# A change to a kernel

A Trainium2 kernel in Tile. Each change is traced through the code before it is run; then its result is given, and at the end why.

## The inputs

From the reference program:

~~~python
D_MODEL = 2048
BATCH = 1
SEQ = 256
DEPTH = 2
N_EVEN = (DEPTH + 1) // 2
N_ODD = DEPTH // 2
D_FF = 256 * ((8 * D_MODEL + 3 * 256 - 1) // (3 * 256))
A_WIDTH = D_MODEL
A_CHUNK = 128
A_GROUP = 128
A_HEADS = A_WIDTH // A_GROUP
B_HEAD_DIM = 64
B_WIDTH = D_MODEL
B_HEADS = B_WIDTH // B_HEAD_DIM
B_GROUPS = 4
B_HPG = B_HEADS // B_GROUPS
B_STATE = 128
B_CONV = 4
B_CHUNK = 128
B_CONV_CH = B_WIDTH + 2 * B_GROUPS * B_STATE
AB_IN = 2 * A_WIDTH + B_WIDTH + B_CONV_CH + B_HEADS
AB_MIX = A_WIDTH + B_WIDTH
ATT_HEAD_DIM = 128
N_ATT_HEADS = D_MODEL // ATT_HEAD_DIM
D_HEADS = N_ATT_HEADS // 4
C_HEADS = N_ATT_HEADS - D_HEADS
C_WIDTH = C_HEADS * ATT_HEAD_DIM
D_WIDTH = D_HEADS * ATT_HEAD_DIM
CD_IN = 3 * (C_WIDTH + D_WIDTH)
CD_MIX = C_WIDTH + D_WIDTH
C_QBLOCK = 128
MOBA_BLOCK = 256
MOBA_TOPK = 3
MOBA_QSUB = 32
kernel_name = "hybrid_gmlp_ssd_stickbreak_moba_block"
~~~

The reference program's inputs, by name, type and shape:

~~~text
x: float32 [1, 256, 2048]
c: float32 [1, 2048]
norm_mix_g: float32 [2, 2048]
norm_ffn_g: float32 [2, 2048]
ada_w: float32 [2, 2048, 12288]
ada_b: float32 [2, 12288]
ffn_w_gate: float32 [2, 2048, 5632]
ffn_w_up: float32 [2, 2048, 5632]
ffn_w_down: float32 [2, 5632, 2048]
ab_w_in: float32 [1, 2048, 9248]
ab_w_out: float32 [1, 4096, 2048]
gm_ln_g: float32 [1, 2048]
gm_ln_b: float32 [1, 2048]
gm_w_s: float32 [1, 16, 128, 128]
gm_b_s: float32 [1, 16, 128]
ssd_conv_w: float32 [1, 4, 3072]
ssd_conv_b: float32 [1, 3072]
ssd_dt_bias: float32 [1, 32]
ssd_a_log: float32 [1, 32]
ssd_d: float32 [1, 32]
ssd_norm_g: float32 [1, 2048]
cd_w_in: float32 [1, 2048, 6144]
cd_w_out: float32 [1, 2048, 2048]
moba_q_norm_g: float32 [1, 128]
moba_k_norm_g: float32 [1, 128]
~~~

## The kernel

This version passes the check below. Parts that the changes do not touch are left out, as marked.

~~~python
from collections import deque
from contextlib import ExitStack
import concourse.bass as bass
import concourse.tile as tile
from concourse import mybir
from concourse._compat import with_exitstack
F32 = mybir.dt.float32
F32R = mybir.dt.float32r
AF = mybir.ActivationFunctionType
OP = mybir.AluOpType
AX = mybir.AxisListType
PSUM = bass.MemoryType.PSUM
P = 128
S = 256
D = 2048
KT = D // P
# ... lines 17 to 24 left out
GROUPS = ((0, 4), (4, 5), (9, 7))
FGROUPS = ((0, 8), (8, 8))
FPAIRS = 6
W_AHEAD = 4000
LAGS = (2, 4, 6)
W_BUFS = 4
A_BUFS = 3
FIRST_A = (7, 8, 9)
# ... lines 33 to 39 stand in the diff
ORDER = ("x4", "v0", "x5", "v1", "x0", "v2", "x1", "v3", "x2", "z0", "x3", "z1", "z2", "z3")
LN_AT = 9
GM_AT = (9, 11, 12, 13)
SSD_AT = (12, 14, 16, 18)
@with_exitstack
def trunk(ctx: ExitStack, tc: tile.TileContext, x, c, norm_mix_g, norm_ffn_g, ada_w, ada_b,
          ffn_w_gate, ffn_w_up, ffn_w_down, ab_w_in, ab_w_out, gm_ln_g, gm_ln_b, gm_w_s, gm_b_s,
# ... lines 47 to 49 left out
    V, A, G, T = nc.vector, nc.scalar, nc.gpsimd, nc.tensor
    cst = ctx.enter_context(tc.tile_pool(name="cst", bufs=1))
    res = ctx.enter_context(tc.tile_pool(name="res", bufs=1))
    hp = ctx.enter_context(tc.tile_pool(name="hp", bufs=1))
    dram = ctx.enter_context(tc.tile_pool(name="dram", bufs=1, space=bass.MemoryType.DRAM))
    stg = ctx.enter_context(tc.tile_pool(name="stg", bufs=3))
    adp = ctx.enter_context(tc.tile_pool(name="adp", bufs=3))
    blk = ctx.enter_context(tc.tile_pool(name="blk", bufs=14))
    tmp = ctx.enter_context(tc.tile_pool(name="tmp", bufs=6))
# ... lines 59 to 66 left out
    def t2(dt=F32):
        return tmp.tile([P, 512], dt, tag="t2", name="t2", bufs=6)
    def t1(dt=F32):
        return tmp.tile([P, S], dt, tag="t1", name="t1", bufs=6)
    def small(n, name):
        return tmp.tile([P, 8], F32, tag="sm", name=name, bufs=6)[:, 0:n]
    def pm():
        return psM.tile([P, 512], F32, tag="m", name="pm")
    ident = cst.tile([P, P], F32, name="ident")
    G.memset(ident, 0.0)
    G.affine_select(out=ident, in_=ident, compare_op=OP.not_equal, fill=1.0, base=0,
                    pattern=[[-1, P]], channel_multiplier=1)
    ones = cst.tile([P, P], F32, name="ones")
    G.memset(ones, 1.0)
    both_rows = t1()
    rows1, rows2 = both_rows[:, 0:P], both_rows[:, P:S]
    more_rows = t1()
    rows3, rows4 = more_rows[:, 0:P], more_rows[:, P:S]
    for r in (rows1, rows2, rows4):
        G.memset(r, 0.0)
    crow = t1()[:, 0:P]
# ... lines 88 to 98 stand in the diff
    eps6 = cst.tile([P, 1], F32, name="eps6")
    G.memset(eps6, 1e-6)
    eps5 = cst.tile([P, 1], F32, name="eps5")
    G.memset(eps5, 1e-5)
    identR = cst.tile([HB, HB], F32R, name="identR")
    V.tensor_copy(identR, ident[0:HB, 0:HB])
    def rowview(ap):
        return ap.rearrange("l (k p) -> (l k) p", p=P)
    def small_loads():
        for dst, src in ((rows2[0:96, :], ssd_conv_w[0].rearrange("j (k p) -> (j k) p", p=P)),
                         (rows2[96:120, :], ssd_conv_b[0].rearrange("(k p) -> k p", p=P)),
                         (rows4[0:96, :], ada_b[1].rearrange("(k p) -> k p", p=P)),
# ... lines 111 to 117 left out
            nc.sync.dma_start(dst, src)
            yield
    def to_cols(rows, name):
        ps = pm()
        T.transpose(ps[:, 0:P], rows, ident)
        t = cst.tile([P, P], F32, name=name)
# ... lines 124 to 130 stand in the diff
        T.matmul(o, ah, bl, start=False, stop=False, skip_group_check=True)
        T.matmul(o, al, bh, start=False, stop=last, skip_group_check=True)
    def mm(o, a, b, first=True, last=True):
        return T.matmul(o, a, b, start=first, stop=last, skip_group_check=True)
    ct, sel = {}, {}
    with tc.high_priority(offset=100000):
        silu_c = A.activation(crow[0:KT, :], crow[0:KT, :], AF.Silu)
        psc = pm()
        T.transpose(psc[:, 0:KT], crow[0:KT, :], ident[0:KT, 0:KT])
        ct[1] = cst.tile([P, KT], F32, name="ct1")
        V.tensor_copy(ct[1], psc[:, 0:KT])
    def more_cols():
        for nr, t in crows:
            n = KT * nr
            csil = t1()[0:n, 0:P].rearrange("g (r b) -> g r b", b=nr)
            for b in range(nr):
                last = A.activation(csil[:, :, b], t[0:n, 0:P // nr], AF.Silu)
            psc = pm()
            T.transpose(psc[:, 0:n], csil.rearrange("g r b -> g (r b)"), ident[0:n, 0:n])
            ct[nr] = cst.tile([P, n], F32, name="ct%d" % nr)
            V.tensor_copy(ct[nr], psc[:, 0:n])
            sel[nr] = cst.tile([P, nr], F32, name="sel%d" % nr)
# ... lines 153 to 155 left out
    adab = [None, None]
    mod = [[cst.tile([P, KT], F32, name="mod%d_%d" % (l, i)) for i in range(6)] for l in range(2)]
    have = set()
    def ada_unit(layer, base, stride, width, dst, nr=2):
        side = 2 if nr == 1 else 1
        wide = side * width
        nk = max(1, 1024 // wide)
        row = ada_w.shape[2]
        acc = adp.tile([P, 1024], F32, tag="acc", name="acc", bufs=2)[:, 0:wide]
# ... lines 165 to 172 left out
        def end():
# ... lines 174 to 187 left out
        for g0 in range(0, KT * nr, nk):
            raw = (bt() if nr == 1 and g0 not in FIRST_A else
                   adp.tile([P, 1024], F32, tag="araw", name="araw", bufs=A_BUFS))
# ... lines 191 to 202 left out
    first_mod = []
    gate_rows = {}
    def gate_to_rows(layer, sec):
        ps = pm()
# ... lines 207 to 212 left out
    def queue_sec(layer, sec, n=1):
        bg.append(ada_unit(layer, sec * D, 1024, 1024, [(sec + i // 2, 8 * (i % 2)) for i in range(2 * n)], 2 * n))
    def group_unit(layer, sh, k0, kg, nr=2):
        return ada_unit(layer, sh * D + k0 * P, D, kg * P, [(sh, k0), (sh + 1, k0)], nr)
    def modcol(layer, sec, kt):
        return mod[layer][sec][:, kt:kt + 1]
# ... lines 219 to 223 left out
    pace, npace = [], [0]
# ... lines 225 to 240 left out
    def pump():
# ... lines 242 to 250 left out
        while rate[1] >= 1.0:
            rate[1] -= 1.0
            if not step():
                rate[1] = 0.0
        take(lag[0])
    def need(layer, sec, kt):
        while (layer, sec, kt) not in have and (landed or bg):
            if landed:
# ... lines 259 to 278 stand in the diff
        i = 0
        while i < len(ks):
            n = 2 if i + 1 < len(ks) and ks[i + 1][0] == ks[i][0] + 1 else 1
            yield ks[i:i + n]
            i += n
    later = deque()
    dense_mm = [None]
    behind = [None]
    def run_later():
        while later:
# ... lines 289 to 293 left out
    def dense_ws(w, c0, ks, ahead=W_AHEAD):
        acc = psA.tile([P, 1024], F32, tag="acc", name="accps").rearrange("p (n t) -> p n t", n=4)
        done = 0
        for run in slabs(ks):
            run_prep()
            hi, lo = wslab(w, run[0][0], len(run), c0, 512, ahead)
            ops = []
            for i, (_, (bh, bl)) in enumerate(run):
                done += 1
                ops += [(hi[:, i, :], bh, done == 1, False), (hi[:, i, :], bl, False, False),
                        (lo[:, i, :], bh, False, done == len(ks))]
            if done <= 2:
                order = [(n, o) for i in (0, 2, 1) for n in range(4) for o in ops[i:i + 1]] \
                    + [(n, o) for n in range(4) for o in ops[3:]]
            else:
                order = [(n, o) for i in range(0, len(ops), 3) for n in range(4) for o in ops[i:i + 3]]
            for n, (a, b, first, final) in order:
                dense_mm[0] = T.matmul(acc[:, n, :], a[:, n * P:(n + 1) * P], b, start=first and n % 2 == 0,
                                       stop=final, skip_group_check=True)
            if done >= min(DEFER, len(ks)):
                run_later()
# ... lines 315 to 325 stand in the diff
            full = psA.tile([P, 1024], F32, tag="acc", name="accps").rearrange("p (n t) -> p n t", n=2)
# ... lines 327 to 333 stand in the diff
            begin = head and pi == 0
            made = []
            for j, run in enumerate(part):
                if not begin:
                    run_prep()
                made.append((run, *(ready.popleft() if ready else wslab(w, run[0][0], len(run), c0, 512, ahead))))
# ... lines 340 to 346 stand in the diff
                order = [(n, j, o) for j, o in enumerate(ops) for n in range(2)]
# ... lines 348 to 367 stand in the diff
        for j in range(2):
            ps = pm()
            for i in range(2):
                for cc in range(2):
                    n = 2 * j + i
                    transpose(ps[:, i * S + cc * P:i * S + (cc + 1) * P], src[:, cc, n * P:(n + 1) * P])
            use(j, ps.rearrange("p (n t) -> p n t", n=2))
    def hslot(k):
        return (hp.tile([P, S], F32R, tag="h%d" % k, name="h%d" % k),
                hp.tile([P, S], F32R, tag="l%d" % k, name="l%d" % k))
    def split(dst, src):
        A.activation(dst[0], src, AF.Copy)
        V.tensor_tensor(dst[1], src, dst[0].bitcast(F32), op=OP.subtract)
    xr = res.tile([P, 2, D], F32, name="xr")
    def rstd_of(sqs, scale):
        ps = pm()
# ... lines 384 to 389 left out
    class Ssq:
# ... lines 391 to 393 left out
        def add(self, t):
            if self.i == 0:
                A.activation(self.acc, t, AF.Square)
            else:
                sq = t1()
                A.activation(sq, t, AF.Square)
                V.tensor_tensor(self.acc, self.acc, sq, op=OP.add)
            self.i += 1
        def rstd(self):
            ps = pm()
            for cc in range(2):
                mm(ps[:, cc:cc + 1], self.acc[:, cc * P:(cc + 1) * P], ones[:, 0:1], first=(cc == 0))
            r = cst.tile([P, 2], F32, name="rby")
            A.activation(r, ps[:, 0:2], AF.Sqrt, bias=eps6, scale=1.0 / D)
            V.reciprocal(r, r)
            return r
# ... lines 410 to 425 stand in the diff
        return g
    xs = []
    fdst = []
    def grouped(blocks, groups, layer, sh, make, finish, rates, lags, heads=None, early=0):
        hs = []
        def begin(gi):
            k0, kg = groups[gi]
            if first_mod and gi == 0 and layer == 0 and sh == 0:
                return
            need(layer, sh, k0 + kg - 1)
            if not (early and gi):
                new_pace(QUIET if sh else 0)
            hs.extend(make(k0, kg))
        for gi, (k0, kg) in enumerate(groups):
            if not (early and gi):
                begin(gi)
            last = gi == len(groups) - 1
            rate[0], lag[0] = rates[gi], lags[gi]
            ks = [(k, hs[k]) for k in range(k0, k0 + kg)] if hs else []
            for i, (dense, w, c0, dst) in enumerate(blocks):
# ... lines 446 to 448 left out
                if not ks:
                    acc = opening(w, c0, kg)
                    hs.extend(hm)
                    ks = list(enumerate(hs))
                else:
                    acc = dense(w, c0, ks, ahead=300 if gi == 0 and sh == 0 else W_AHEAD, **args)
                if dst is None:
                    if gi == 0:
                        fdst.append(tb())
                    dst = fdst[i]
                with tc.high_priority(offset=600):
                    if gi == 0:
                        A.activation(dst, acc, AF.Copy)
                    else:
                        V.tensor_tensor(dst, acc, dst, op=OP.add)
                if last:
                    finish(i)
                if gi == 0 and sh == 0 and i == 10:
                    later_cols()
            if early:
                while preps:
                    run_prep()
        return hs
    with tc.high_priority(offset=50000):
        xtok = [xr[:, i // 2, (i % 2) * 1024:(i % 2 + 1) * 1024] for i in range(4)]
        for i in range(4):
            nc.sync.dma_start(xtok[i], x[0, (i // 2) * P:(i // 2 + 1) * P, (i % 2) * 1024:(i % 2 + 1) * 1024])
# ... lines 476 to 483 stand in the diff
        for i in range(8):
            junk = t2()
            with tc.issue_after(silu_c.ins):
                A.activation(junk, xtok[i // 2][:, 512 * (i % 2):512 * (i % 2 + 1)], AF.Square,
                             accum_out=half[:, i:i + 1])
        silus = more_cols()
        V.tensor_reduce(var0, half.rearrange("p (c i) -> p c i", c=2), axis=AX.X, op=OP.add)
        r0 = small(2, "rs")
        with tc.issue_after(silus.ins):
            A.activation(r0, var0, AF.Sqrt, bias=eps6, scale=1.0 / D)
        V.reciprocal(r0, r0)
        diag = t2()[:, 0:S]
        for cc in range(2):
            V.tensor_scalar(diag[:, cc * P:(cc + 1) * P], ident, r0[:, cc:cc + 1], None, op0=OP.mult)
        for k in range(0, KT, 2):
            ps = pm()
            for j in range(2):
                for cc in range(2):
                    src = xtok[2 * cc + (k + j) // 8][:, ((k + j) % 8) * P:((k + j) % 8 + 1) * P]
                    o = j * S + cc * P
                    last = mm(ps[:, o:o + P], src, diag[:, cc * P:(cc + 1) * P], first=(j == 0 and cc == 0))
            for j in range(2):
                xs.append(hp.tile([P, S], F32, tag="l%d" % (k + j), name="xs%d" % (k + j)))
                A.activation(xs[-1], ps[:, j * S:(j + 1) * S], AF.Copy)
        adab[0] = to_cols(rows3, "adab0")
        mixg = adab[0][:, 96:128]
        pre = cst.tile([P, GROUPS[0][1]], F32, name="pre")
        V.scalar_tensor_tensor(pre, adab[0][:, KT:KT + GROUPS[0][1]], 1.0, mixg[:, 0:GROUPS[0][1]],
                               op0=OP.add, op1=OP.mult)
        with tc.issue_after(last.ins):
            psw = pm()
            for t in firsts[10:]:
                mm(psw, ident, t)
        take()
    def opening(w, c0, n):
        new_pace()
        last = {}
        def run(eng, f):
            with (tc.issue_after(last[eng]) if eng in last else ExitStack()):
                i = f()
            last[eng] = i.ins
# ... lines 525 to 531 stand in the diff
                wlast[0] = nc.sync.dma_start(raw[k], w[k * P:(k + 1) * P, c0:c0 + 512])
        def high(k):
            hi[k] = stg.tile([P, 1024], F32R, tag="hi", name="hi", bufs=3)[:, 0:512]
            run("A", lambda: A.activation(hi[k], raw[k], AF.Copy))
# ... lines 536 to 558 stand in the diff
                for c in range(4):
                    run("T", lambda: mm(acc[:, c, :], a[:, c * P:(c + 1) * P], b, first=k == 0 and i == 0 and c % 2 == 0,
                                        last=k == n - 1 and i == 2))
        with tc.high_priority(offset=50000):
            for k in range(n):
# ... lines 564 to 587 stand in the diff
        for k in range(n):
            pump()
        hm.extend(h[k] for k in range(n))
        return acc
    cols = {}
    def later_cols():
        with tc.issue_after(dense_mm[0].ins):
            cols[1] = to_cols(rows1, "cols1")
            cols[2] = to_cols(rows2, "cols2")
            adab[1] = to_cols(rows4, "adab1")
    w_in0 = ab_w_in[0]
    ssd = ctx.enter_context(tc.tile_pool(name="ssd", bufs=1))
# ... lines 600 to 604 left out
    parts0 = {"x": [(dense_ws, w_in0, XBC0 + 512 * i, xb[i]) for i in range(6)],
              "v": [(dense_as, w_in0, D + 512 * b, vt[b]) for b in range(4)],
              "z": [(dense_ws, w_in0, Z0 + 512 * g, zb[g]) for g in range(4)]}
    blocks0 = [parts0[o[0]][int(o[1])] for o in ORDER]
    def xtile(t):
# ... lines 610 to 618 stand in the diff
    dtk = st([P, 2, 2, HB], "dtk")
    atk = st([P, 2, HB], "atk")
    dte = st([P, HB], "dte")
    ath = st([HB, S], "ath", F32R)
    atl = st([HB, S], "atl", F32R)
    dcol = st([P, KT], "dcol")
    hb = st([P, 3, HB], "hb")
    def ssd_dt():
        wdt = t2().rearrange("p (k n) -> p k n", k=KT)
        with tc.issue_after(wlast[0].ins):
            nc.sync.dma_start(wdt, w_in0[:, DT0:DT0 + HB].rearrange("(k p) n -> p k n", p=P))
        wdh = t2(F32R).rearrange("p (k n) -> p k n", k=KT)
        made = A.activation(wdh, wdt, AF.Copy)
        wdl = t2(F32R).rearrange("p (k n) -> p k n", k=KT)
        V.tensor_tensor(wdl, wdt, wdh.bitcast(F32), op=OP.subtract)
# ... lines 634 to 641 left out
        for cc in range(2):
# ... lines 643 to 649 left out
        A.activation(de, de, AF.Exp, scale=-1.0)
        V.tensor_scalar(ds, de, 2.0, None, op0=OP.add)
        V.reciprocal(ds, ds)
        V.tensor_tensor(ds, ds, de, op=OP.mult)
        V.tensor_tensor(dq, ds, ds, op=OP.mult)
# ... lines 655 to 658 left out
        V.tensor_tensor(dp, dp, ds, op=OP.mult)
# ... lines 660 to 670 left out
        for cc in range(2):
# ... lines 672 to 678 left out
    def conv(t):
        s = xtile(t)
        y = t1()
        A.activation(y, s, AF.Identity, bias=cols[2][:, 96 + t:97 + t], scale=cols[2][:, 72 + t:73 + t])
        for j in (2, 1, 0):
            d = 3 - j
            V.scalar_tensor_tensor(y[:, d:S], s[:, 0:S - d], cols[2][:, j * 24 + t:j * 24 + t + 1], y[:, d:S],
                                   op0=OP.mult, op1=OP.add)
        A.activation(s, y, AF.Silu)
    def ssd_group(g):
        bT, cT = xtile(16 + g), xtile(20 + g)
        ps = pm()
        for cc in range(2):
            cs = slice(cc * P, (cc + 1) * P)
            mm(ps[:, cs], bT[:, cs], cT[:, cs], first=(cc == 0))
        T.transpose(ps[:, S:S + P], bT[:, 0:P], ident)
        cbm = tmp.tile([P, 2, P], F32, tag="cbm", name="cbm", bufs=2)
        V.tensor_tensor(cbm, ps[:, 0:S].rearrange("p (c t) -> p c t", c=2),
                        triu[:, None, :].to_broadcast([P, 2, P]), op=OP.mult)
        btok = tmp.tile([P, P], F32, tag="btok", name="btok", bufs=1)
        A.activation(btok, ps[:, S:S + P], AF.Copy)
        xc = []
        for cc in range(2):
            ps = pm()
            for j in range(4):
                T.transpose(ps[:, j * P:(j + 1) * P], xtile(4 * g + j)[:, cc * P:(cc + 1) * P], ident)
            psv = ps.rearrange("p (h e) -> p h e", h=8)
            t = tmp.tile([P, 512], F32, tag="xc", name="xc", bufs=3)
            V.tensor_tensor(t.rearrange("p (h e) -> p h e", h=8), psv,
                            dtk[:, 0, cc, 8 * g:8 * g + 8, None].to_broadcast([P, 8, 64]), op=OP.mult)
            xc.append(t)
# ... lines 710 to 713 left out
        ps = pm()
# ... lines 715 to 717 left out
        for j in range(4):
# ... lines 719 to 726 left out
            for i in range(2):
                for cc in range(2):
                    cs = slice(i * S + cc * P, i * S + (cc + 1) * P)
                    A.activation(m[:, cs], bc[:, cs], AF.Relu, bias=atk[:, cc, 2 * kt + i:2 * kt + i + 1],
                                 scale=-1.0)
# ... lines 732 to 746 left out
    sums = st([P, 2, 4], "sums")
# ... lines 748 to 752 left out
        V.tensor_reduce(nmu, sums, axis=AX.X, op=OP.add)
# ... lines 754 to 759 left out
        V.tensor_reduce(rv, sqs, axis=AX.X, op=OP.add)
        A.activation(rv, rv, AF.Sqrt, bias=eps5, scale=1.0 / D)
# ... lines 762 to 767 left out
        for cc in range(2):
# ... lines 769 to 776 left out
        ps = pm()
# ... lines 778 to 797 left out
        V.tensor_tensor(zb[g], xb[g], zb[g], op=OP.mult)
# ... lines 799 to 825 left out
    for l, sec, n in ((0, 5, 1), (1, 0, 2), (1, 2, 1), (1, 3, 2), (1, 5, 1)):
# ... lines 827 to 830 left out
    ksm = [(k, hm[k]) for k in range(KT)]
    rate[0] = RATE
    for b in range(4):
        acc = dense_ws(w_in0, 512 * b, ksm)
        finish0(14 + b)
        with tc.high_priority(offset=600):
            A.activation(acc, acc, AF.Gelu_apprx_tanh)
            for h in range(4):
                V.tensor_tensor(mix(b, h), acc[:, h, :].rearrange("p (c t) -> p c t", c=2), mix(b, h), op=OP.mult)
    w_out0 = ab_w_out[0]
    def gate_tile(layer, sec, b):
        need(layer, sec, KT - 1)
# ... lines 843 to 849 stand in the diff
            xc = xr[:, cc, c0:c0 + 512]
            if scale is None:
                V.tensor_tensor(y[:, cc, :], acc[cc], g, op=OP.mult)
            else:
# ... lines 854 to 860 stand in the diff
                add(1)
# ... lines 862 to 869 stand in the diff
        else:
            for cc in range(2):
                V.scalar_tensor_tensor(y[:, cc, :], acc[:, cc, :], scale[:, cc:cc + 1], g, op0=OP.mult, op1=OP.mult)
        xc = xr[:, :, c0:c0 + 512]
        V.tensor_tensor(xc, y, xc, op=OP.add)
        for cc in range(2):
            if store:
                nc.sync.dma_start(out[0, cc * P:(cc + 1) * P, c0:c0 + 512], xr[:, cc, c0:c0 + 512])
            if stats is not None:
                stats.add(cc, b)
    class Stats:
        def __init__(self, name):
            self.part = cst.tile([P, 2, 4], F32, name="part" + name)
            self.r = cst.tile([P, 2], F32, name="rstd" + name)
            self.eps = cst.tile([P, 2], F32, name="eps" + name)
        def add(self, cc, b):
            junk = t2()
            c = slice(cc, cc + 1)
            sq = A.activation(junk, xr[:, cc, 512 * b:512 * (b + 1)], AF.Square, accum_out=self.part[:, cc, b:b + 1])
            if b == 2:
                e = self.eps[:, c]
                V.tensor_reduce(e, self.part[:, cc, 0:3], axis=AX.X, op=OP.add)
                V.tensor_scalar(e, e, 1.0 / D, 1e-6, op0=OP.mult, op1=OP.add)
                if cc == 1:
                    with tc.issue_after(sq.ins):
                        A.activation(small(1, "warm"), eps6, AF.Sqrt)
            if b == 3:
                self.sqrt = A.activation(self.r[:, c], self.part[:, cc, 3:4], AF.Sqrt, bias=self.eps[:, c],
                                         scale=1.0 / D).ins
        def end(self, cc):
            c = slice(cc, cc + 1)
            V.reciprocal(self.r[:, c], self.r[:, c])
# ... lines 902 to 912 stand in the diff
            if c * 4 >= len(self.hs) or (c, cc) in self.xn:
                return None
            t = self.xn[(c, cc)] = t2()
            src, r = xr[:, cc, 512 * c:512 * (c + 1)], self.stats.r[:, cc:cc + 1]
            if c:
                return A.activation(t, src, AF.Copy, scale=r).ins
            for i in (0, S):
                if on_dve:
                    last = V.tensor_scalar(t[:, i:i + S], src[:, i:i + S], r, None, op0=OP.mult)
                else:
                    last = A.activation(t[:, i:i + S], src[:, i:i + S], AF.Copy, scale=r)
            return last.ins
        def high(self, k, ps, dst):
            return A.activation(self.hs[k][0][:, dst], ps, AF.Identity, bias=modcol(self.layer, self.sh, k),
                                scale=self.gs[k]).ins
        def value(self, k, ps, t):
            return V.tensor_scalar(t, ps, self.gs[k], modcol(self.layer, self.sh, k), op0=OP.mult, op1=OP.add).ins
        def low(self, k, t, dst):
            h, l = self.hs[k]
            return V.tensor_tensor(l[:, dst], t, h[:, dst].bitcast(F32), op=OP.subtract).ins
        def head(self, cc):
            dst = slice(cc * P, (cc + 1) * P)
            with tc.high_priority(offset=600):
                if cc == 0:
# ... lines 937 to 953 stand in the diff
                with tc.issue_after(act):
                    if cc == 0:
                        self.stats.add(1, 3)
                        act = self.stats.sqrt
                    else:
                        act = self.scale(1, 1)
                for k in range(4):
                    t = t1()[:, 0:P]
                    with tc.issue_after(dve):
                        self.value(k, ps[k], t)
                        dve = self.low(k, t, dst)
                        if (cc, k) == (0, 2):
                            self.stats.end(1)
                self.last = act, dve
                if cc:
                    pace[:] = [self.last] * 4
        def pair(self, j, paced):
            c = j // 2
            with tc.high_priority(offset=600), ExitStack() as behind:
                behind.enter_context(tc.issue_after(dense_mm[0].ins))
                if paced:
                    for i in self.last:
                        behind.enter_context(tc.issue_after(i))
                ps = pm()
                for i in range(2):
# ... lines 979 to 991 stand in the diff
                    pace.extend([self.last] * 2)
        def queue(self, j0, n, paced=True):
            for j in range(j0, j0 + n):
                preps.append(lambda j=j: self.pair(j, paced))
    ya = []
    for k in range(KT):
        h = hslot(k)
        split([t.rearrange("p (c t) -> p c t", c=2) for t in h], mix(k // 4, k % 4))
        ya.append(h)
    for b in range(4):
        g = gate_tile(0, 2, b)
        acc = dense_as(w_out0, 512 * b, [(k, ya[k]) for k in range(KT)])
        finish0(18 + b)
        with tc.high_priority(offset=600):
            residual(acc, g, b)
    rby = ssqy.rstd()
    yb = []
    for k in range(KT):
        z = zb[k // 4][:, k % 4, :]
        h = hslot(k)
        A.activation(h[0], z, AF.Copy, scale=cols[1][:, 64 + k:65 + k])
        V.scalar_tensor_tensor(h[1], z, cols[1][:, 64 + k:65 + k], h[0].bitcast(F32), op0=OP.mult, op1=OP.subtract)
        yb.append(h)
# ... lines 1015 to 1024 stand in the diff
        new_pace(QUIET)
        n = Norm(stats, layer, sh, gcols, g0)
        with tc.high_priority(offset=600):
            n.slots(0, KT)
        n.queue(2, 6)
        return n
    def ffn_split(sg, f, a):
# ... lines 1032 to 1034 left out
        later.append(lambda: flip(sg, use))
        for n in range(4):
            a.append((f + n, (ah[:, n, :], al[:, n, :])))
    def ffn_in(layer, hf, f0, nb, a, head=None):
        ks = [(k, hf[k]) for k in range(KT)]
        for b in range(nb):
            c0 = (f0 + 4 * b) * P
            acc = dense_as(ffn_w_gate[layer], c0, ks, head=head if b == 0 else None)
# ... lines 1043 to 1045 left out
            acc = dense_as(ffn_w_up[layer], c0, ks)
            with tc.high_priority(offset=600):
                V.tensor_tensor(sg, acc, sg, op=OP.mult)
                ffn_split(sg, f0 + 4 * b, a)
    def ffn_out(layer, a, stats=None, store=False, then=None):
# ... lines 1051 to 1060 stand in the diff
            hs = normf.slots(k0, kg)
        if k0:
            preps.append(lambda: [normf.scale(k0 // 4, cc) for cc in range(2)])
        normf.queue(k0 // 2 if k0 else 2, kg // 2 if k0 else kg // 2 - 2, not k0)
        return hs
    a = []
    fblocks = []
    for b in range(FPAIRS):
        fblocks.append((dense_as, ffn_w_gate[0], 512 * b, None))
        fblocks.append((dense_as, ffn_w_up[0], 512 * b, None))
    def finishf(i):
        t = fdst[i]
        with tc.high_priority(offset=600):
# ... lines 1074 to 1084 left out
    stats = Stats("m1")
    ffn_out(0, a, stats, then=(cd_w_in[0], VD0))
    w_in1, w_out1 = cd_w_in[0], cd_w_out[0]
# ... lines 1088 to 1101 left out
    def v_block(c0, head=None):
        acc = dense_as(w_in1, c0, ks1, head=head)
        t = bt().rearrange("p (c n) -> p c n", c=2)
        with tc.high_priority(offset=600):
# ... lines 1106 to 1109 left out
    for c0, gcol in ((QD0, 80), (KD0, 81)):
        acc = dense_ws(w_in1, c0, ks1)
        t = b4()
        with tc.high_priority(offset=600):
# ... lines 1114 to 1128 left out
        ps = pm()
# ... lines 1130 to 1143 left out
        ps = pm()
# ... lines 1145 to 1148 left out
        ps = pm()
# ... lines 1150 to 1155 left out
    for g in range(3):
        acc = dense_ws(w_in1, QC0 + 512 * g, ks1)
        qT = b4()
        with tc.high_priority(offset=600):
            A.activation(qT, acc, AF.Copy, scale=SCALE)
        acc = dense_ws(w_in1, KC0 + 512 * g, ks1)
        kT = b4()
        with tc.high_priority(offset=600):
            A.activation(kT, acc, AF.Copy)
        ws = []
        for h in range(4):
# ... lines 1167 to 1184 left out
            ws.append(w)
        vc = v_block(VC0 + 512 * g)
        for h, w in enumerate(ws):
            po = pm()
            mm(po[:, 0:S], vc[:, 0, h * P:(h + 1) * P], w[:, 0:S], last=False)
            mm(po[:, P:S], vc[:, 1, h * P:(h + 1) * P], w[:, S:384], first=False)
            y_out(4 * g + h, po[:, 0:S])
    def ypair(k):
        yh, yl = ys[k // 4]
        return yh[:, k % 4, :], yl[:, k % 4, :]
    korder = list(range(12, 16)) + list(range(12))
# ... lines 1196 to 1205 stand in the diff
    ffn_in(1, norm2.hs, 0, 6, a, norm2.head)
    ffn_out(1, a)
    a = []
    ffn_in(1, norm2.hs, 24, 5, a)
    ffn_out(1, a, None, True)
_INS = ["x", "c", "norm_mix_g", "norm_ffn_g", "ada_w", "ada_b", "ffn_w_gate", "ffn_w_up", "ffn_w_down",
# ... lines 1212 to 1214 left out
def kernel(**inputs):
# ... lines 1216 to 1220 left out
    for name in _INS:
        a = _np.ascontiguousarray(inputs[name])
        arrays[f"in_{name}"] = a
        args.append(nc.dram_tensor(f"in_{name}", a.shape, mybir.dt.from_np(a.dtype), kind="ExternalInput").ap())
    args.append(nc.dram_tensor("out_0", (1, S, D), F32, kind="ExternalOutput").ap())
# ... lines 1226 to 1229 left out
~~~

## The check

Each version is built for the chip and then run in the instruction-level simulator with its race detector on. The run must end, and the outputs must be finite and agree with the reference within bounds. A version can fail by a data race, a semaphore race, a deadlock, NaN or inf, wrong values, a read of memory that it has not written, or a refusal by the build. The simulator fills memory that was never written with NaN and refuses most reads of bytes that still belong to an earlier tile. Tile gives a tile its slot at its first write; tiles of one tag take their slots in the order in which the code first writes them, while other ready work may be reordered; a deadlock over slots is found when the kernel is built.

## Change 1, to the kernel above

~~~diff
--- before.py
+++ after.py
@@ -33,7 +33,7 @@
 SMALLS_AT = 4
 QUIET = 8
 RATES = (1.3, 0.92, 0.0)
-RATE = 0.7
+RATE = 0.75
 F_RATES = (0.8, 0.62)
 R_F1 = 0.5
 DEFER = 6
@@ -88,11 +88,10 @@
     crows = [(2, t1()[:, 0:P]), (4, t1()[:, 0:P])]
     with tc.high_priority(offset=100000):
         nc.sync.dma_start(crow[0:KT, :], c[0].rearrange("(g p) -> g p", p=P))
-    def first_rows():
         for nr, t in crows:
-            nc.sync.dma_start(t[0:KT * nr, 0:P // nr], c[0].rearrange("(g r) -> g r", r=P // nr))
-        nc.sync.dma_start(rows3[0:96, :], ada_b[0].rearrange("(k p) -> k p", p=P))
-        nc.sync.dma_start(rows3[96:128, :], norm_mix_g.rearrange("l (k p) -> (l k) p", p=P))
+            nc.scalar.dma_start(t[0:KT * nr, 0:P // nr], c[0].rearrange("(g r) -> g r", r=P // nr))
+    first_rows = {8: lambda: nc.sync.dma_start(rows3[0:96, :], ada_b[0].rearrange("(k p) -> k p", p=P)),
+                  9: lambda: nc.sync.dma_start(rows3[96:128, :], norm_mix_g.rearrange("l (k p) -> (l k) p", p=P))}
     triu = cst.tile([P, P], F32, name="triu")
     G.affine_select(out=triu, in_=ones, compare_op=OP.is_ge, fill=0.0, base=0,
                     pattern=[[1, P]], channel_multiplier=-1)
@@ -124,7 +123,7 @@
         A.activation(t, ps[:, 0:P], AF.Copy)
         return t
     def transpose(dst, src):
-        T.transpose(dst, src, ident)
+        return T.transpose(dst, src, ident)
     def mm3(o, a, b, first, last):
         (ah, al), (bh, bl) = a, b
         T.matmul(o, ah, bh, start=first, stop=False, skip_group_check=True)
@@ -259,20 +258,21 @@
                 take()
             else:
                 step()
-    def wslab(w, k0, nk, c0, ncol, ahead, own=False):
+    def wslab(w, k0, nk, c0, ncol, ahead, own=False, order=(None, None)):
         with tc.high_priority(offset=ahead):
             raw = stg.tile([P, 1024], F32, tag="raw", name="raw", bufs=W_BUFS)[:, 0:nk * ncol]
             rk = raw.rearrange("p (k n) -> p k n", k=nk)
             wlast[0] = nc.sync.dma_start(rk, w[k0 * P:(k0 + nk) * P, c0:c0 + ncol].rearrange("(k p) n -> p k n", p=P))
             after = pace[2 * npace[0] - 1] if 0 < 2 * npace[0] <= len(pace) and not own else None
             npace[0] += 1
+            after = after or order
             hi = bt(F32R) if own else stg.tile([P, 1024], F32R, tag="hi", name="hi", bufs=3)[:, 0:nk * ncol]
-            with (tc.issue_after(after[0]) if after else ExitStack()):
+            with (tc.issue_after(after[0]) if after[0] else ExitStack()):
                 A.activation(hi, raw, AF.Copy)
             lo = bt(F32R) if own else stg.tile([P, 1024], F32R, tag="lo", name="lo", bufs=3)[:, 0:nk * ncol]
             if wlast[1] is None and pace:
                 after = pace[0]
-            with (tc.issue_after(after[1]) if after else ExitStack()):
+            with (tc.issue_after(after[1]) if after[1] else ExitStack()):
                 wlast[1] = V.tensor_tensor(lo, raw, hi.bitcast(F32), op=OP.subtract)
         return hi.rearrange("p (k n) -> p k n", k=nk), lo.rearrange("p (k n) -> p k n", k=nk)
     def slabs(ks):
@@ -315,11 +315,15 @@
             pump()
         return acc
     ready = deque()
-    def prefetch(w, c0):
-        for j in range(3):
-            ready.append(wslab(w, 2 * j, 2, c0, 512, W_AHEAD, own=j > 0))
+    def prefetch(w, c0, j, order=(None, None)):
+        ready.append(wslab(w, 2 * j, 2, c0, 512, W_AHEAD, own=True, order=order))
         return wlast[1].ins
-    def dense_as(w, c0, ks, ahead=W_AHEAD, head=None, tail=False):
+    held = []
+    def run_held():
+        while held:
+            with tc.issue_after(dense_mm[0].ins):
+                dense_mm[0] = held.pop(0)()
+    def dense_as(w, c0, ks, ahead=W_AHEAD, head=None, tail=False, hold=False):
         if tail:
             accs = [pm(), pm()]
         else:
@@ -327,7 +331,7 @@
             accs = [full[:, 0, :], full[:, 1, :]]
         runs = list(slabs(ks))
         parts = [runs[:2]] if head else []
-        end = len(runs) - 2 * tail
+        end = len(runs) - 3 * tail
         parts += [[r] for r in runs[2 * len(parts):end]] + ([runs[end:]] if tail else [])
         done = 0
         for pi, part in enumerate(parts):
@@ -340,7 +344,8 @@
             done += sum(len(run) for run in part)
             ops = [(r, i, x) for r in range(len(part)) for x in range(3) for i in range(len(part[r]))]
             if begin:
-                ops = [(r, i, x) for x in (0, 2, 1) for r in range(len(part)) for i in range(len(part[r]))]
+                ops = [(r, i, x) for xs in ((0, 2), (1,)) for r in range(len(part)) for i in range(len(part[r]))
+                       for x in xs]
             if len(part) > 1:
                 order = [(n, j, o) for n in range(2) for j, o in enumerate(ops)]
             else:
@@ -348,20 +353,22 @@
             for n, j, (r, i, x) in order:
                 if begin and (n, j) in ((0, 0), (0, len(ops) - 2)):
                     head(int(j > 0))
-                if begin and n == 1 and j == len(ops) // 2:
+                if begin and n == 1 and j == 8:
                     run_prep()
                 run, hi, lo = made[r]
                 bh, bl = run[i][1]
-                if len(part) > 1 and n == 1 and j == 0:
-                    behind[0] = dense_mm[0].ins
-                with (tc.issue_after(behind[0]) if behind[0] else ExitStack()):
-                    dense_mm[0] = mm(accs[n], (bl if x == 1 else bh)[:, n * P:(n + 1) * P], (lo if x == 2 else hi)[:, i, :],
-                                     first=pi == 0 and j == 0, last=pi == len(parts) - 1 and j == len(ops) - 1)
-                behind[0] = None
+                def product(n=n, j=j, i=i, x=x, bh=bh, bl=bl, hi=hi, lo=lo, last=pi == len(parts) - 1):
+                    return mm(accs[n], (bl if x == 1 else bh)[:, n * P:(n + 1) * P], (lo if x == 2 else hi)[:, i, :],
+                              first=pi == 0 and j == 0, last=last and j == len(ops) - 1)
+                if hold and len(part) > 1 and n == 1 and j >= len(ops) - 2:
+                    held.append(product)
+                    continue
+                with (tc.issue_after(dense_mm[0].ins) if len(part) > 1 and n == 1 and j == 0 else ExitStack()):
+                    dense_mm[0] = product()
             if done >= min(DEFER, len(ks)):
                 run_later()
             for _ in part:
-                if not (tail and done > len(ks) - 8):
+                if not (tail and done > len(ks) - 16):
                     pump()
         return accs if tail else full
     def flip(src, use):
@@ -410,16 +417,19 @@
     def new_pace(n=0):
         quiet[0] = n
         pace.clear()
-        npace[0] = len(ready)
-    def adaln(k, gs, sh):
-        t = t1()
+        npace[0] = len(ready) + 1 if ready else 0
+    def adaln(k, gs, sh, minus):
+        h, t = hslot(k), t1()
+        A.activation(h[0], xs[k], AF.Identity, bias=sh, scale=gs)
+        i = A.activation(t, h[0].bitcast(F32), AF.Identity, bias=minus)
         with (tc.issue_after(pace[-2][1]) if len(pace) > 1 else ExitStack()):
-            V.tensor_scalar(t, xs[k], gs, sh, op0=OP.mult, op1=OP.add)
-        h = hslot(k)
-        i = A.activation(h[0], xs[k], AF.Identity, bias=sh, scale=gs)
-        j = V.tensor_tensor(h[1], t, h[0].bitcast(F32), op=OP.subtract)
+            j = V.scalar_tensor_tensor(h[1], xs[k], gs, t, op0=OP.mult, op1=OP.subtract)
         pace.append((i.ins, j.ins))
         return h
+    def negative(layer, sec, k0, n):
+        m = cst.tile([P, n], F32, name="ns_%d_%d_%d" % (layer, sec, k0))
+        V.tensor_scalar(m, mod[layer][sec][:, k0:k0 + n], -1.0, None, op0=OP.mult)
+        return m
     def gains(layer, sec, k0, n, gcols, g0):
         g = cst.tile([P, n], F32, name="gs_%d_%d_%d" % (layer, sec, k0))
         V.tensor_tensor(g, mod[layer][sec][:, k0:k0 + n], gcols[:, g0 + k0:g0 + k0 + n], op=OP.mult)
@@ -476,8 +486,8 @@
         firsts = []
         for t in group_unit(0, 0, *GROUPS[0], nr=1):
             firsts.append(t[:, 0:512])
-            if len(firsts) == 2:
-                first_rows()
+            if len(firsts) in first_rows:
+                first_rows[len(firsts)]()
             take()
         var0 = small(2, "var0")
         half = small(8, "half")
@@ -525,7 +535,8 @@
             if eng == "T":
                 dense_mm[0] = i
             return i
-        raw, hi, lo, ps, g, h, t = {}, {}, {}, {}, {}, {}, {}
+        raw, hi, lo, g, b, h = {}, {}, {}, {}, {}, {}
+        minus, b_all = cst.tile([P, n - 1], F32, name="minus"), [None]
         def load(k):
             raw[k] = stg.tile([P, 1024], F32, tag="raw", name="raw", bufs=W_BUFS)[:, 0:512]
             with tc.issue_after(wlast[0].ins):
@@ -536,23 +547,41 @@
         def low(k):
             lo[k] = stg.tile([P, 1024], F32R, tag="lo", name="lo", bufs=3)[:, 0:512]
             wlast[1] = run("V", lambda: V.tensor_tensor(lo[k], raw[k], hi[k].bitcast(F32), op=OP.subtract))
-        def sums_of(k):
-            ps[k] = pm()
+        def sums_of(ks):
+            m = len(ks)
+            sums = pm()[:, 0:128 * m].rearrange("p (i k n) -> p i k n", i=2, k=m)
             for i in range(2):
-                j = k + i * n
-                run("T", lambda: mm(ps[k][:, i:i + 1], first_mod[0][:, j * P:(j + 1) * P], ones[:, 0:1], first=i == 0))
-        def modulation(k):
-            g[k] = cst.tile([P, 2], F32, name="open%d" % k)
-            run("V", lambda: V.tensor_scalar(g[k][:, 1:2], ps[k][:, 1:2], mixg[:, k:k + 1], pre[:, k:k + 1],
-                                             op0=OP.mult, op1=OP.add))
-            run("V", lambda: V.tensor_scalar(g[k][:, 0:1], ps[k][:, 0:1], adab[0][:, k:k + 1], None, op0=OP.add))
+                for j, k in enumerate(ks):
+                    a = first_mod[0][:, (k + i * n) * P:(k + i * n + 1) * P]
+                    run("T", lambda: mm(sums[:, i, j, :], a, ones[:, 0:64], first=i == 0 and j == 0))
+            return sums[:, :, :, 0]
+        def modulation(ks, sums):
+            k0, m = ks[0], len(ks)
+            t = cst.tile([P, 2, m], F32, name="open%d" % k0)
+            gain, shift = t[:, 0, :], t[:, 1, :]
+            if m == 1:
+                run("V", lambda: V.tensor_scalar(gain, sums[:, 1, :], mixg[:, k0:k0 + 1], pre[:, k0:k0 + 1],
+                                                 op0=OP.mult, op1=OP.add))
+            else:
+                run("V", lambda: V.tensor_tensor(gain, sums[:, 1, :], mixg[:, k0:k0 + m], op=OP.mult))
+                run("V", lambda: V.tensor_tensor(gain, gain, pre[:, k0:k0 + m], op=OP.add))
+            run("V", lambda: V.tensor_tensor(shift, sums[:, 0, :], adab[0][:, k0:k0 + m], op=OP.add))
+            for j, k in enumerate(ks):
+                g[k], b[k] = gain[:, j:j + 1], shift[:, j:j + 1]
+            b_all[0] = shift
         def operand(k):
             h[k] = hslot(k)
-            run("A", lambda: A.activation(h[k][0], xs[k], AF.Identity, bias=g[k][:, 0:1], scale=g[k][:, 1:2]))
-            t[k] = t1()
-            run("V", lambda: V.tensor_scalar(t[k], xs[k], g[k][:, 1:2], g[k][:, 0:1], op0=OP.mult, op1=OP.add))
+            run("A", lambda: A.activation(h[k][0], xs[k], AF.Identity, bias=b[k], scale=g[k]))
         def rest(k):
-            run("V", lambda: V.tensor_tensor(h[k][1], t[k], h[k][0].bitcast(F32), op=OP.subtract))
+            t = t1()
+            if k == 0:
+                run("V", lambda: V.tensor_scalar(t, xs[k], g[k], b[k], op0=OP.mult, op1=OP.add))
+                yield
+                run("V", lambda: V.tensor_tensor(h[k][1], t, h[k][0].bitcast(F32), op=OP.subtract))
+            else:
+                run("A", lambda: A.activation(t, h[k][0].bitcast(F32), AF.Identity, bias=minus[:, k - 1:k]))
+                yield
+                run("V", lambda: V.scalar_tensor_tensor(h[k][1], xs[k], g[k], t, op0=OP.mult, op1=OP.subtract))
         acc = psA.tile([P, 1024], F32, tag="acc", name="accps").rearrange("p (n t) -> p n t", n=4)
         def products(k):
             for i, (a, b) in enumerate(((hi[k], h[k][0]), (lo[k], h[k][0]), (hi[k], h[k][1]))):
@@ -564,24 +593,25 @@
                 load(k)
             high(0)
             low(0)
-            sums_of(0)
-            modulation(0)
+            one, more = sums_of([0]), sums_of(list(range(1, n)))
+            modulation([0], one)
             high(1)
             operand(0)
-            sums_of(1)
-            modulation(1)
-            rest(0)
+            low0 = rest(0)
+            next(low0)
+            modulation(list(range(1, n)), more)
+            next(low0, None)
             products(0)
+            run("V", lambda: V.tensor_scalar(minus, b_all[0], -1.0, None, op0=OP.mult))
             for k in range(1, n):
                 operand(k)
-                rest(k)
+                low_k = rest(k)
+                next(low_k)
                 if k + 1 < n:
                     high(k + 1)
-                    sums_of(k + 1)
                 low(k)
+                next(low_k, None)
                 products(k)
-                if k + 1 < n:
-                    modulation(k + 1)
         pace[:] = [(last["A"], last["V"])] * 4
         npace[0] = 1
         behind[0] = dense_mm[0].ins
@@ -610,9 +640,9 @@
         return xb[t // 4][:, t % 4, :]
     hm = []
     def make0(k0, kg):
-        gs = gains(0, 1, k0, kg, mixg, 0)
+        gs, ns = gains(0, 1, k0, kg, mixg, 0), negative(0, 0, k0, kg)
         for j in range(kg):
-            hm.append(adaln(k0 + j, gs[:, j:j + 1], modcol(0, 0, k0 + j)))
+            hm.append(adaln(k0 + j, gs[:, j:j + 1], modcol(0, 0, k0 + j), ns[:, j:j + 1]))
         if len(hm) == KT:
             ssd_dt()
         return hm[k0:]
@@ -843,7 +873,7 @@
         g = tmp.tile([P, 512], F32, tag="gate", name="gate", bufs=2)
         nc.sync.dma_start(g, gate_rows[(layer, sec)][512 * b:512 * (b + 1)].partition_broadcast(P))
         return g
-    def residual(acc, g, b, scale=None, stats=None, store=False, after=None):
+    def residual(acc, g, b, scale=None, stats=None, store=False, then=None):
         y = tb()
         c0 = 512 * b
         def add(cc):
@@ -854,7 +884,11 @@
                 V.scalar_tensor_tensor(y[:, cc, :], acc[cc], scale[:, cc:cc + 1], g, op0=OP.mult, op1=OP.mult)
             return V.tensor_tensor(xc, y[:, cc, :], xc, op=OP.add).ins
         if isinstance(acc, list):
-            with (tc.issue_after(after) if after else ExitStack()):
+            if then:
+                prefetch(*then, 0)
+                with tc.issue_after(prefetch(*then, 1)):
+                    mid = add(0)
+            else:
                 add(0)
             if store:
                 nc.sync.dma_start(out[0, 0:P, c0:c0 + 512], xr[:, 0, c0:c0 + 512])
@@ -862,8 +896,10 @@
                 nc.sync.dma_start(out[0, P:S, c0:c0 + 512], xr[:, 1, c0:c0 + 512])
             else:
                 stats.add(0, b)
+                prefetch(*then, 2, (None, mid))
                 stats.end(0)
                 stats.second = lambda: add(1)
+                stats.fourth = lambda order: prefetch(*then, 3, order)
             return
         if scale is None:
             V.tensor_tensor(y, acc, g[:, None, :].to_broadcast([P, 2, 512]), op=OP.mult)
@@ -902,11 +938,13 @@
     class Norm:
         def __init__(self, stats, layer, sh, gcols, g0):
             self.stats, self.layer, self.sh, self.gcols, self.g0 = stats, layer, sh, gcols, g0
-            self.hs, self.gs, self.xn = [], {}, {}
+            self.hs, self.gs, self.ns, self.xn = [], {}, {}, {}
         def slots(self, k0, n):
             g = gains(self.layer, self.sh + 1, k0, n, self.gcols, self.g0)
+            m = negative(self.layer, self.sh, k0, n)
             for k in range(k0, k0 + n):
                 self.gs[k] = g[:, k - k0:k - k0 + 1]
+                self.ns[k] = m[:, k - k0:k - k0 + 1]
                 self.hs.append(hslot(k))
             return self.hs[k0:k0 + n]
         def scale(self, c, cc, on_dve=False):
@@ -937,17 +975,21 @@
                     with tc.issue_after(self.stats.sqrt):
                         act = self.scale(1, 0)
                     dve = self.scale(0, 0, True)
-                    with tc.issue_after(dve):
-                        dve = self.stats.second()
                 else:
                     act, dve = self.last
                     with tc.issue_after(act):
                         act = self.scale(0, 1)
+                    dve = self.stats.fourth((self.stats.sqrt, dve))
                 two = [pm(), pm()]
                 with tc.issue_after(dense_mm[0].ins):
                     for k in range(4):
-                        transpose(two[k // 2][:, k % 2 * P:(k % 2 + 1) * P], self.xn[(0, cc)][:, k * P:(k + 1) * P])
+                        dense_mm[0] = transpose(two[k // 2][:, k % 2 * P:(k % 2 + 1) * P],
+                                                self.xn[(0, cc)][:, k * P:(k + 1) * P])
+                run_held()
                 ps = [two[k // 2][:, k % 2 * P:(k % 2 + 1) * P] for k in range(4)]
+                if cc == 0:
+                    with tc.issue_after(dve):
+                        dve = self.stats.second()
                 for k in range(4):
                     with tc.issue_after(act):
                         act = self.high(k, ps[k], dst)
@@ -979,13 +1021,15 @@
                     for cc in range(2):
                         o = ((2 * j + i) % 4) * P
                         transpose(ps[:, i * S + cc * P:i * S + (cc + 1) * P], self.xn[(c, cc)][:, o:o + P])
+                hs = [self.hs[2 * j + i] for i in range(2)]
+                for i in range(2):
+                    self.high(2 * j + i, ps[:, i * S:(i + 1) * S], slice(0, S))
                 ts = [t1(), t1()]
                 for i in range(2):
-                    self.value(2 * j + i, ps[:, i * S:(i + 1) * S], ts[i])
+                    act = A.activation(ts[i], hs[i][0].bitcast(F32), AF.Identity, bias=self.ns[2 * j + i]).ins
                 for i in range(2):
-                    act = A.activation(self.hs[2 * j + i][0], ts[i], AF.Copy).ins
-                for i in range(2):
-                    dve = self.low(2 * j + i, ts[i], slice(0, S))
+                    dve = V.scalar_tensor_tensor(hs[i][1], ps[:, i * S:(i + 1) * S], self.gs[2 * j + i], ts[i],
+                                                 op0=OP.mult, op1=OP.subtract).ins
                 self.scale(c + 1, j % 2)
                 if paced:
                     self.last = act, dve
@@ -1015,10 +1059,9 @@
     stats = Stats("f0")
     for b in range(4):
         g = gate_tile(0, 2, b)
-        acc = dense_as(w_out0, 512 * b, [(KT + k, yb[k]) for k in range(KT)], tail=b == 3)
-        after = prefetch(ffn_w_gate[0], 0) if b == 3 else None
+        acc = dense_as(w_out0, 512 * b, [(KT + k, yb[k]) for k in range(KT)], tail=b == 3, hold=b == 3)
         with tc.high_priority(offset=600):
-            residual(acc, g, b, rby, stats, after=after)
+            residual(acc, g, b, rby, stats, then=(ffn_w_gate[0], 0) if b == 3 else None)
     def norm_in(stats, layer, sh, gcols, g0):
         need(layer, sh, KT - 1)
         need(layer, sh + 1, KT - 1)
@@ -1051,10 +1094,9 @@
         for b in range(4):
             tail = b == 3 and (store or stats is not None)
             g = gate_tile(layer, 5, b)
-            acc = dense_as(ffn_w_down[layer], 512 * b, a, tail=tail)
-            after = prefetch(*then) if then and tail else None
+            acc = dense_as(ffn_w_down[layer], 512 * b, a, tail=tail, hold=tail and not store)
             with tc.high_priority(offset=600):
-                residual(acc, g, b, None, stats, store, after)
+                residual(acc, g, b, None, stats, store, then if tail else None)
     normf = Norm(stats, 0, 3, cols[1], 32)
     def makef(k0, kg):
         with tc.high_priority(offset=600):
@@ -1196,10 +1238,9 @@
     stats = Stats("f1")
     for b in range(4):
         g = gate_tile(1, 2, b)
-        acc = dense_as(w_out1, 512 * b, [(k, ypair(k)) for k in korder], tail=b == 3)
-        after = prefetch(ffn_w_gate[1], 0) if b == 3 else None
+        acc = dense_as(w_out1, 512 * b, [(k, ypair(k)) for k in korder], tail=b == 3, hold=b == 3)
         with tc.high_priority(offset=600):
-            residual(acc, g, b, None, stats, after=after)
+            residual(acc, g, b, None, stats, then=(ffn_w_gate[1], 0) if b == 3 else None)
     norm2 = norm_in(stats, 1, 3, cols[1], 3 * KT)
     rate[0] = R_F1
     a = []
~~~

### Trace

1. Hunks in order.
   - `RATE` 0.7 to 0.75.
   - The `crows` DMAs move to `nc.scalar`; the `rows3` DMAs fire at `len(firsts)` 8 and 9.
   - `transpose` returns its instruction.
   - `wslab` gains `order`.
   - `prefetch` loads one slab per call, always `own=True` (`bt()` tiles), four slabs in all.
   - `dense_as` has a three-run tail, `held` products and a new head order.
   - `new_pace` changes its count.
   - `adaln` uses `negative` and a fused low part; tags `h%d`, `l%d`, `t1`.
   - `opening` batches its sums in PSUM and makes `rest` a generator; tags `m`, `t1`, `h%d`, `l%d`.
   - `make0`, `residual`, `Norm.slots`, `head`, `pair` and the callers follow.

2. Is `rows3` fully written before `to_cols(rows3, "adab0")`? `firsts[10:]` is consumed, so the list is meant to pass 9 entries. For width 512 and `nr=1`, `wide` is 1024, `nk` is 1 and the raw loop makes 16 trips. Rows 0:96 and 96:128 are then written, ahead of the transpose in the code. The unit's yields are left out, but nothing printed contradicts this. The `crows` tiles are written by DMAs on the ACT queue before `more_cols` reads them, and Tile supplies the waits.

3. `wslab`: with no pace, `after = after or order` gives `(None, None)`, and both uses now test `after[0]` and `after[1]`. A tuple of two Nones is truthy but is never used as an instruction. This closes.

4. `prefetch` slots: the first two runs of the head block pop slabs 0 and 1, leaving slab 2. `head(1)`, reached at n=0, j=10 of 12 ops, appends slab 3 before the later parts pop. `FGROUPS[0]` has eight k, thus four runs, which use exactly four slabs. Raw tiles number four, equal to `W_BUFS`.

5. Tail: `made` takes three slabs at once, against `bufs=3` for `hi` and `lo`, so it fits. The held ops are the last two of n=1 (`r=2, x=2, i=0,1`). They pin one `lo` tile and the last high operand until `run_held()`. No stg `lo` is requested in between, because the prefetches are `own`. Hence no cycle there.

6. `head(0)`: could the transposes wait on `add(1)`, which itself needs the held products? The transposes read `xn[(0, 0)]`, made from `add(0)`, `stats.add(0, b)` and `stats.end(0)`; these need `accs[0]` only. `run_held()` follows the transposes and `second()` follows `run_held()`. The held products keep `first=False` in their own bank, and the transposes go to the banks of `two`, so no `first_mm` clears that sum. The number of `m` buffers is in a left-out line.

7. `sums_of`: for `[0]`, 128 columns of one `pm()` tile; for `[1, 2, 3]`, 384 columns viewed as 2 × 3 × 64. The first product of each tile has `first=True`, the others False. The Trainium skill's PSUM page says a `first_mm` matmul clears the bits over the whole bank and that a later matmul overwrites where its bit is clear. The groups use disjoint columns, so each gets its own sum. `modulation` reads `sums[:, 1, :]` as the only PSUM operand beside `mixg`, which is legal. `pre[:, 1:4]` lies inside its four columns.

8. Arithmetic of `rest(k)` for k ≥ 1: `minus[:, k - 1:k]` is the negated shift of k = 1..3, written after `modulation(list(range(1, n)), more)` and before its read. `t = h - shift`, then `xs*g - t`, which is x·g + shift − h. The values are right.

9. Where do the operands of that last instruction live? The printed lines are:
   - `xs.append(hp.tile([P, S], F32, tag="l%d" % (k + j), ...))`, for k + j = 0..15;
   - in `hslot(k)`, `hp.tile([P, S], F32R, tag="l%d" % k, ...)`;
   - `hp = ctx.enter_context(tc.tile_pool(name="hp", bufs=1))`.

   So `xs[k]` and `h[k][1]` share the single slot of tag `l<k>`. `h[k][1]` is a distinct, later tile of that tag, and it receives the slot at its first write. That needs `xs[k]` released, and the release depends on all accessors of `xs[k]`.

10. In the old code, what was the first write of `h[k][1]`? It was `V.tensor_tensor(h[k][1], t[k], h[k][0].bitcast(F32), ...)`. It did not read `xs[k]`; the two readers, the ACT high part and the DVE `tensor_scalar` into `t[k]`, came before it. The slot could pass on.

11. New code, first trips of `opening`. k=0 keeps the old form: `tensor_scalar(t, xs[0], ...)`, then `tensor_tensor(h[0][1], t, ...)`, so `l0` is handed over. k=1 runs `operand(1)`, which reads `xs[1]` and writes tag `h1`; next `t` is made from `h[1][0]`; then `V.scalar_tensor_tensor(h[k][1], xs[k], g[k], t, ...)`. This instruction reads `xs[1]` and is the first write of the new `l1` tile. It cannot start until `l1` is free, and `l1` is not free until this instruction, the last reader of `xs[1]`, has finished. It waits on itself. k=2 and k=3 repeat this on `l2` and `l3`.

12. Does any earlier write to `h[k][1]` obtain the slot? `operand` writes only `h[k][0]`, and `hslot` only declares tiles. An earlier write would not help either, since `xs[k]` still has a later reader. No second buffer exists for these tags.

13. `adaln` has the same shape: `V.scalar_tensor_tensor(h[1], xs[k], gs, t, ...)` with `h = hslot(k)`, for k = 4..15 through `make0`. The middle trip k=9 waits on `l9`, the last, k=15, on `l15`. The old form consumed `xs[k]` into `t` first.

14. `pair` also fuses the low part, but its inputs are `ps` in PSUM and `ts[i]` from `t1`, while `hs[i][1]` has tag `l%d`. No operand shares the output's slot. One input is PSUM and one is SBUF, which is legal.

15. Weighing: scheduling, slots and PSUM use in the tail, held and prefetch changes close as far as printed. The fused low part in `opening` and `adaln` needs a slot that its own input occupies. This does not depend on the schedule, and it is first met at k=1 of `opening`, when the build assigns slots. The forecast is a slot deadlock found by the build.

Verdict before the run: it deadlocks (chance of passing: 5 in 100).

### Result

The version deadlocked.

~~~text
DeadlockException: Deadlock detected!
Tile araw_469 (needed by I-470, InstDMACopy from kernel.py::195) is waiting for a slot of tag 'araw' (without tag= or offset=, a tile's tag is its name) of pool 'adp' (bufs=3); all of that tag's slots are held by araw_463, araw_465, araw_467.
Tile l1_399 (needed by I-407, InstTensorScalarPtr from kernel.py::584) is waiting for a slot of tag 'l1' (without tag= or offset=, a tile's tag is its name) of pool 'hp' (bufs=1); all of that tag's slots are held by xs1_239.
Tile raw_531 (needed by I-532, InstDMACopy from kernel.py::265) is waiting for a slot of tag 'raw' (without tag= or offset=, a tile's tag is its name) of pool 'stg' (bufs=4); all of that tag's slots are held by raw_352, raw_354, raw_484, raw_506.
Tile hi_486 (needed by I-487, InstActivation from kernel.py::271) is waiting for a slot of tag 'hi' (without tag= or offset=, a tile's tag is its name) of pool 'stg' (bufs=3); all of that tag's slots are held by hi_373, hi_403, hi_425.
If the tiles on a line above must be live at the same time, raise bufs= for their tag or give some of them another tag.
  line 1267, in kernel: with tile.TileContext(nc, schedule_with_timeline_sim=True) as tc:
~~~

## Trying a fix

Step 11 found this fault: I-407 at line 584 needs `l1_399` while `xs1_239` holds the only `l1` slot; step 13 finds it again in `adaln`. The last read of `xs[k]` must end before `h[k][1]` is first written, so the fused result goes through `t`.

~~~diff
--- before.py
+++ after.py
@@ -424,5 +424,6 @@
         i = A.activation(t, h[0].bitcast(F32), AF.Identity, bias=minus)
         with (tc.issue_after(pace[-2][1]) if len(pace) > 1 else ExitStack()):
-            j = V.scalar_tensor_tensor(h[1], xs[k], gs, t, op0=OP.mult, op1=OP.subtract)
+            j = V.scalar_tensor_tensor(t, xs[k], gs, t, op0=OP.mult, op1=OP.subtract)
+        A.activation(h[1], t, AF.Copy)
         pace.append((i.ins, j.ins))
         return h
@@ -582,5 +583,6 @@
                 run("A", lambda: A.activation(t, h[k][0].bitcast(F32), AF.Identity, bias=minus[:, k - 1:k]))
                 yield
-                run("V", lambda: V.scalar_tensor_tensor(h[k][1], xs[k], g[k], t, op0=OP.mult, op1=OP.subtract))
+                run("V", lambda: V.scalar_tensor_tensor(t, xs[k], g[k], t, op0=OP.mult, op1=OP.subtract))
+                run("A", lambda: A.activation(h[k][1], t, AF.Copy))
         acc = psA.tile([P, 1024], F32, tag="acc", name="accps").rearrange("p (n t) -> p n t", n=4)
         def products(k):
~~~

The fused instruction now overwrites `t`, so `xs[k]` can be released before the copy first writes the low tile. The copy writes F32R, as the high parts do, and needs no new tile. It adds one ACT instruction per k and keeps each `t` longer among six buffers. The prefetch of eight `own` tiles from `bt()` and the held tail products come later in the code, where the first deadlock may have hidden a second one. Chance of passing: 77 in 100.

The patched version passed the check.

The passing run confirms that `t` breaks the cycle, in a simulator run and not on a chip; neither hunk was tested alone. The patch cures the fault and keeps the fused arithmetic, but the low half now also waits for an ACT copy. The forecast's "one ACT instruction per k" is true for k = 1..15; k=0 keeps its form and gains none. The tag in the `xs.append` line is another place to mend.

## Why change 1 failed

Tile gives a slot at a tile's first write and frees it after every accessor of the tile that held it; with one buffer, one instruction cannot be both last reader of the old tile and first writer of the new. This comes from Tile's slot rule and the code. Before the change, `tensor_scalar` put the scaled `xs[k]` into `t`, and the write of `h[k][1]` read only `t` and `h[k][0]`.

On a chip. The build stops while the instructions are being ordered, so no program exists and nothing reaches a chip.

The trace in hindsight. The verdict was right. Step 11 decided it, resting on the shared tag of step 9. Step 5 undercounts by one: the two held products, `i=0` and `i=1`, each read the high half of their own operand, so two high operands are pinned and not one; its conclusion stands.

The recount agrees: 12 ops in the head block with j = 10, columns 128 and 384, three `minus` columns, and k = 4..15 in `adaln`.

Step 2 leans on the left-out yields and step 6 leaves the number of `m` buffers open. The passing run settles both for a version that keeps those lines.

To carry over. When a change fuses two instructions so that one reads an old tile and first-writes a new one, check whether the new tile has to take the old one's slot, as it does when the two share a tag with `bufs=1`; if it has to, the slot can never be handed over, whether or not that instruction is the old tile's last reader.
